# A change to a kernel

A Trainium2 kernel in Tile. Each change is traced through the code before it is run; then its result is given, and at the end why.

## The inputs

From the reference program:

~~~python
D_MODEL = 2048
BATCH = 1
SEQ = 512
DEPTH = 1
PLE_DIM = 256
RW_HEADS = 16
RW_HEAD_DIM = 64
RW_WIDTH = RW_HEADS * RW_HEAD_DIM
DECAY_LORA = 64
AAA_LORA = 64
FOX_HEADS = 16
FOX_HEAD_DIM = 64
FOX_WIDTH = FOX_HEADS * FOX_HEAD_DIM
Q_BLOCK = 128
NORM_EPS = 1e-6
GN_EPS = 64e-5
RW_COLS = 4 * RW_WIDTH + DECAY_LORA + AAA_LORA
FOX_COLS = 4 * FOX_WIDTH + FOX_HEADS
GATE_COLS = 2 * D_MODEL
N_IN = RW_COLS + FOX_COLS + GATE_COLS
kernel_name = 'hybrid_rwkv7_fox_gated_merge'
_first_inputs = setup_inputs
_narrow_inputs = setup_inputs
~~~

The reference program's inputs, by name, type and shape:

~~~text
x: float32 [1, 512, 2048]
p: float32 [1, 1, 512, 256]
norm_g: float32 [1, 2048]
w_in: float32 [1, 2048, 12432]
rw_shift_mu: float32 [1, 4224]
rw_w0: float32 [1, 1024]
rw_w_lora_up: float32 [1, 64, 1024]
rw_a0: float32 [1, 1024]
rw_a_lora_up: float32 [1, 64, 1024]
rw_k_k: float32 [1, 1024]
rw_k_a: float32 [1, 1024]
rw_r_k: float32 [1, 16, 64]
rw_ln_g: float32 [1, 1024]
rw_ln_b: float32 [1, 1024]
fox_b_f: float32 [1, 16]
w_up_rwkv: float32 [1, 1024, 2048]
w_up_fox: float32 [1, 1024, 2048]
w_out: float32 [1, 2048, 2048]
ple_proj: float32 [1, 256, 2048]
ple_gate_w: float32 [1, 2048, 2048]
ple_norm_g: float32 [1, 2048]
final_norm_g: float32 [2048]
~~~

## The kernel

This version passes the check below. Parts that the changes do not touch are left out, as marked.

~~~python
import math
from contextlib import ExitStack
import numpy as np
import concourse.bass as bass
import concourse.tile as tile
from concourse import mybir
from concourse.masks import make_identity
F32 = mybir.dt.float32
F32R = mybir.dt.float32r
AF = mybir.ActivationFunctionType
ALU = mybir.AluOpType
AX = mybir.AxisListType
PSUM = bass.MemoryType.PSUM
DRAM = bass.MemoryType.DRAM
P = 128
T = 512
D = 2048
KT = D // P
NPAIR = 8
NC = 8
C0 = math.exp(-0.5)
NORM_EPS = 1e-6
GN_EPS = 64e-5
NEG = -3.0e38
EARLY = 6
PC_NG, PC_PNG, PC_FNG = 0, 16, 32
PC_MU = 48
PC_W0, PC_A0, PC_KK, PC_KA, PC_RK = 81, 89, 97, 105, 113
PC_LNG, PC_LNB = 121, 137
PC_BF = 153
PC_N = 154
LAT = 1.0
class Tensor:
    def __init__(self, eng):
        self.eng, self.t = eng, 0.0
    def matmul(self, out, lhsT, rhs, start, stop):
        m, n = lhsT.free_size(), rhs.free_size()
        self.eng.matmul(out, lhsT, rhs, start=start, stop=stop)
        if rhs.dtype == F32R:
            self.t += max(m / 1.2, n / 2.4) + 3
        else:
            self.t += max(2 * m / 1.2, 4 * n / 2.4) + 6
    def transpose(self, out, in_, ident):
        self.eng.transpose(out, in_, ident)
        self.t += 110
class Streams:
    WAIT = "wait"
    def __init__(self, pe):
        self.pe, self.live = pe, []
    def spawn(self, gen):
        self.live.append([self.pe.t, gen])
    def drive(self, main):
        waiting = False
        while True:
# ... lines 55 to 65 left out
            try:
                waiting = next(main) == self.WAIT
            except StopIteration:
                break
        assert not self.live
def build(tc, a, out, dbg=None):
    nc = tc.nc
    ctx = ExitStack()
    dbg = dbg or {}
    v, s, g, dma = nc.vector, nc.scalar, nc.gpsimd, nc.sync
    pe = Tensor(nc.tensor)
    const = ctx.enter_context(tc.tile_pool(name="const", bufs=1))
    wp = ctx.enter_context(tc.tile_pool(name="wp", bufs=3))
    dr = ctx.enter_context(tc.tile_pool(name="dr", bufs=2, space=DRAM))
    act = ctx.enter_context(tc.tile_pool(name="act", bufs=32))
    psm = ctx.enter_context(tc.tile_pool(name="psm", bufs=2, space=PSUM))
    slabs = []
    AHEAD = 4
    made = [0]
    def plan(src, n, nk=KT, slab=8):
        ids = []
        for c in range(0, nk, slab):
            k = min(slab, nk - c)
            raw = [src[n, :, c * P : (c + k) * P], None]
            for j in range(0, k, 4):
                ids.append(len(slabs))
                slabs.append([raw, j, min(4, k - j), None])
        return ids
    def piece(i):
        while made[0] <= min(i + min(AHEAD, 1 + i), len(slabs) - 1):
            one = slabs[made[0]]
            raw, j, k, _ = one
            if raw[1] is None:
                w = raw[0].free_size()
                raw[1] = wp.tile([P, 1024], F32, tag="raw", bufs=2, name=f"raw{made[0]}")
                dma.dma_start(raw[1][:, :w], raw[0])
            n = k * P
            src = raw[1][:, j * P : j * P + n]
            hi = wp.tile([P, 512], F32R, tag="hi", bufs=5, name=f"hi{made[0]}")
            lo = wp.tile([P, 512], F32R, tag="lo", bufs=5, name=f"lo{made[0]}")
            s.copy(hi[:, :n], src)
            v.tensor_tensor(lo[:, :n], src, hi[:, :n].bitcast(F32), op=ALU.subtract)
            one[3] = (hi, lo)
            made[0] += 1
        return slabs[i][3]
    def step(ps, w, x, start, stop):
        pe.matmul(ps, w[0], x[0], start=start, stop=False)
        pe.matmul(ps, w[0], x[1], start=False, stop=False)
        pe.matmul(ps, w[1], x[0], start=False, stop=stop)
    def product(ps, ids, xs):
        n = len(xs)
        for kt in range(n):
            hi, lo = piece(ids[kt // 4])
            k = slice((kt % 4) * P, (kt % 4 + 1) * P)
            step(ps, (hi[:, k], lo[:, k]), xs[kt], kt == 0, kt == n - 1)
            yield
    def psmain(name):
        return psm.tile([P, T], F32, tag="main", name=name)
    w_lora, w_rw, w_fx, w_gate, w_up, w_out, w_pp, w_pg = [], {}, {}, {}, {}, [], [], []
    def lay_plan():
        first, second = plan(a["w_lora"], 0, slab=4), plan(a["w_mix"], 0, slab=4)
        slabs[:] = [slabs[i] for pair in zip(first, second) for i in pair]
        w_lora.extend(range(0, 8, 2))
        w_rw[0, 0] = range(1, 8, 2)
        for p in range(NPAIR):
            for i in range(4):
                if (p, i) != (0, 0):
                    w_rw[p, i] = plan(a["w_mix"], 8 * p + i)
            for i in range(4):
                w_fx[p, i] = plan(a["w_mix"], 8 * p + 4 + i)
        for n in range(KT + EARLY):
            if n < KT:
                w_gate[0, n] = plan(a["w_gate"], n)
            if n >= EARLY:
                w_up[0, n - EARLY] = plan(a["w_up_rw"], n - EARLY, 8)
        for n in range(KT):
            w_gate[1, n] = plan(a["w_gate"], KT + n)
            w_up[1, n] = plan(a["w_up_fox"], n, 8)
        for n in range(KT):
            w_out.append(plan(a["w_out"], n))
        for n in range(KT):
            if n % 4 == 0:
                w_pp.append(plan(a["w_pp"], n // 4, 8))
            w_pg.append(plan(a["w_pg"], n))
    lay_plan()
    pc = const.tile([P, PC_N], F32, name="pc")
    nc.scalar.dma_start(pc, a["pc"])
    ident = const.tile([P, P], F32, name="ident")
    make_identity(nc, ident)
    ones = const.tile([P, P], F32, name="ones")
    g.memset(ones, 1.0)
    bones = const.tile([P, P], F32, name="bones")
    g.memset(bones, 0.0)
    g.memset(bones[0:64, 0:64], 1.0)
    g.memset(bones[64:128, 64:128], 1.0)
    incl = const.tile([P, P], F32, name="incl")
    g.affine_select(out=incl, in_=ones, pattern=[[1, P]], compare_op=ALU.is_ge, fill=0.0, base=0, channel_multiplier=-1)
    sm = const.tile([P, P], F32, name="sm")
    for h in range(2):
        hs = slice(64 * h, 64 * h + 64)
        g.affine_select(out=sm[hs, 0:64], in_=ones[hs, 0:64], pattern=[[1, 64]], compare_op=ALU.is_gt, fill=0.0, base=0, channel_multiplier=-1)
        g.affine_select(out=sm[hs, 64:128], in_=ones[hs, 0:64], pattern=[[1, 64]], compare_op=ALU.is_ge, fill=0.0, base=0, channel_multiplier=-1)
    rmask = const.tile([P, NC, 64], F32, name="rmask")
    g.memset(rmask, 1.0)
    g.memset(rmask[:, :, 0:1], 0.0)
    ninit = const.tile([P, 8, 32], F32, name="ninit")
# ... lines 172 to 175 left out
    mhalf = const.tile([P, NC], F32, name="mhalf")
    g.memset(mhalf, -0.5)
    omu = const.tile([P, 33], F32, name="omu")
    v.tensor_scalar(omu, pc[:, PC_MU : PC_MU + 33], -1.0, 1.0, op0=ALU.mult, op1=ALU.add)
    hwa = const.tile([P, 16], F32, name="hwa")
    v.tensor_scalar(hwa, pc[:, PC_W0 : PC_W0 + 16], 0.5, None, op0=ALU.mult)
    omka = const.tile([P, 8], F32, name="omka")
    v.tensor_scalar(omka, pc[:, PC_KA : PC_KA + 8], -1.0, 1.0, op0=ALU.mult, op1=ALU.add)
    def rsqrt_mean(pool, ps, dst):
        m = pool.tile([P, T], F32, tag="sq", bufs=2, name="rs_m")
        y2 = pool.tile([P, T], F32, tag="sq", bufs=2, name="rs_y2")
        v.tensor_scalar(m, ps, 1.0 / D, NORM_EPS, op0=ALU.mult, op1=ALU.add)
        s.activation(dst, m, AF.Ln)
        s.activation(dst, dst, AF.Exp, scale=-0.5)
        v.tensor_tensor(y2, dst, dst, op=ALU.mult)
        v.tensor_tensor(y2, y2, m, op=ALU.mult)
        v.tensor_scalar(y2, y2, -0.5, 1.5, op0=ALU.mult, op1=ALU.add)
        v.tensor_tensor(dst, dst, y2, op=ALU.mult)
    rb = const.tile([P, T], F32, name="rb")
    la = const.tile([P, T], F32, name="la")
    lup = const.tile([P, 1024], F32, name="lup")
    cq = const.tile([P, 4, 16], F32, name="cq")
    cdr = dr.tile([16, T], F32, tag="cdr", bufs=1, name="cdr")
    ydr_rw = [dr.tile([P, T], F32, tag=f"yrw{p}", bufs=1, name=f"yrw{p}") for p in range(NPAIR)]
    ydr_fx = [dr.tile([P, T], F32, tag=f"yfx{p}", bufs=1, name=f"yfx{p}") for p in range(NPAIR)]
    sigp = ctx.enter_context(tc.tile_pool(name="sigp", bufs=2))
    mix = ExitStack()
    psx = mix.enter_context(tc.tile_pool(name="psx", bufs=1, space=PSUM))
    def shifted(pool, ps, mi, dst):
        zt = pool.tile([P, T + 1], F32, tag="zt", bufs=2, name=f"zt{mi}")
        g.memset(zt[:, 0:1], 0.0)
        v.tensor_tensor(zt[:, 1 : T + 1], ps, rb, op=ALU.mult)
        s.activation(dst, zt[:, 1 : T + 1], AF.Copy, scale=omu[:, mi : mi + 1])
        v.scalar_tensor_tensor(dst, zt[:, 0:T], pc[:, PC_MU + mi : PC_MU + mi + 1], dst, op0=ALU.mult, op1=ALU.add)
    xs = []
    small = {}
    def prelude():
        pre = ExitStack()
        xin = pre.enter_context(tc.tile_pool(name="xin", bufs=2))
        wf = xin.tile([P, 256], F32, bufs=1, name="wf")
        wfh = xin.tile([P, 256], F32R, bufs=1, name="wfh")
        wfl = xin.tile([P, 256], F32R, bufs=1, name="wfl")
# ... lines 218 to 221 left out
        acc = xin.tile([P, T], F32, bufs=1, name="acc")
        ps_l, ps_r = psmain("lora"), psmain("rw0_0")
        ps_f = psx.tile([P, T], F32, tag="A", bufs=2, name="fl")
        def load(kt):
            xt = xin.tile([P, T], F32, tag="xt", bufs=8, name=f"x{kt}")
            dma.dma_start(xt, a["xT"][kt])
            xh = act.tile([P, T], F32R, tag="b", name=f"xh{kt}")
            xl = act.tile([P, T], F32R, tag="b", name=f"xl{kt}")
# ... lines 230 to 235 left out
            else:
                sq = xin.tile([P, T], F32, tag="sq", bufs=2, name=f"sq{kt}")
                s.activation(sq, xt, AF.Square)
                g.tensor_tensor(acc, acc, sq, op=ALU.add)
        for kt in range(KT):
            while len(xs) <= min(kt + kt // 2, KT - 1):
                load(len(xs))
            if kt == 13:
                ps = psx.tile([P, T], F32, tag="A", bufs=2, name="ssq")
# ... lines 245 to 256 left out
        zf = sigp.tile([P, T], F32, tag="sg", bufs=2, name="zf")
# ... lines 258 to 261 left out
    def forget_gates():
        zf = small["zf"]
        yield 8000
        pt = psx.tile([P, 4, 16], F32, tag="A", bufs=2, name="zft")
        for i in range(4):
            pe.transpose(pt[:, i, :], zf[0:16, i * P : (i + 1) * P], ident[0:16, 0:16])
        u, e, q, w, lf = (const.tile([P, 4, 16], F32, name=f"fl_{n}") for n in "ueqwf")
        v.tensor_copy(u, pt)
        s.activation(e, u, AF.Abs)
        s.activation(e, e, AF.Exp, scale=-1.0)
        v.tensor_scalar(q, e, 2.0, None, op0=ALU.add)
        v.reciprocal(q, q)
        v.tensor_tensor(e, e, q, op=ALU.mult)
        v.tensor_tensor(q, e, e, op=ALU.mult)
        g.memset(w, 2.0 / 19)
        for n in range(17, 0, -2):
            v.tensor_tensor(w, w, q, op=ALU.mult)
            v.tensor_scalar(w, w, 2.0 / n, None, op0=ALU.add)
        v.tensor_tensor(w, w, e, op=ALU.mult)
        v.scalar_tensor_tensor(lf, u, 0.0, w, op0=ALU.min, op1=ALU.subtract)
        yield 11000
        pcq = psx.tile([P, 4, 16], F32, tag="A", bufs=2, name="pcq")
        for i in range(4):
            for j in range(i + 1):
                pe.matmul(pcq[:, i, :], incl if j == i else ones, lf[:, j, :], start=(j == 0), stop=(j == i))
        v.tensor_copy(cq, pcq)
        yield 1500
        pcr = psx.tile([16, T], F32, tag="A", bufs=2, name="pcr")
        for i in range(4):
            pe.transpose(pcr[:, i * P : (i + 1) * P], cq[:, i, :], ident)
        cr = sigp.tile([P, T], F32, tag="sg", bufs=2, name="cr")
        v.tensor_copy(cr[0:16], pcr)
        dma.dma_start(cdr, cr[0:16])
    def b2(name):
        return big.tile([P, T], F32, tag="b2", bufs=10, name=name)
    def b4(shape, name):
        return big.tile(shape, F32, tag="b4", bufs=8, name=name)
    def psa(shape, name):
        return psx.tile(shape, F32, tag="A", bufs=2, name=name)
    def c3(t):
        return t.rearrange("p (c t) -> p c t", t=64)
    def rw_mixer(p, r, k, vv, gg):
        col = lambda base: pc[:, base + p : base + p + 1]
        sg = b2(f"sg{p}")
        s.activation(sg, gg, AF.Tanh, scale=0.5)
        v.scalar_tensor_tensor(sg, sg, 1.0, gg, op0=ALU.add, op1=ALU.mult)
# ... lines 308 to 316 left out
        pw = big.tile([P, NC, 65], F32, tag="pw", bufs=1, name=f"pw{p}")
        g.memset(pw[:, :, 0:1], 1.0)
        s.activation(pw[:, :, 1:65], c3(lcs), AF.Exp, scale=-C0)
        s.activation(lcs, lcs, AF.Exp, scale=C0)
        ip = lcs
        pcs = big.tile([64, 2, NC, 1], F32, tag="pcs", bufs=2, name=f"pcs{p}")
# ... lines 323 to 326 left out
        s.activation(kr, k, AF.Copy, scale=col(PC_KK))
# ... lines 328 to 330 left out
        for c in range(NC):
            pe.matmul(pn[:, :, c], kr2[:, c * 64 : c * 64 + 64], bones[:, 0:128:64], start=True, stop=True)
        ns2 = big.tile([64, 2, NC, 1], F32, tag="ns2", bufs=2, name=f"ns2{p}")
        n2 = ns2.rearrange("p h c o -> p h (c o)")
# ... lines 335 to 344 left out
        v.tensor_tensor(bk[:, :, 0:64], c3(kr), c3(ip), op=ALU.mult)
        v.tensor_scalar(aa, aa, col(PC_KA), omka[:, p : p + 1], op0=ALU.mult, op1=ALU.add)
        v.tensor_tensor(k, k, aa, op=ALU.mult)
        v.tensor_tensor(bk[:, :, 64:128], c3(k), c3(ip), op=ALU.mult)
        v.scalar_tensor_tensor(r, r, col(PC_RK), k, op0=ALU.mult, op1=ALU.mult)
        yield 6000
        ps = psa([P, T], f"bo{p}")
        pe.matmul(ps, bones, r, start=True, stop=True)
        bv = b2(f"bv{p}")
        v.tensor_tensor(bv, ps, vv, op=ALU.mult)
        xst = b4([P, 2, NC, 64], f"xst{p}")
        xut = b4([P, 2, NC, 64], f"xut{p}")
        ps = psa([P, 4, 2, 64], f"vt{p}")
        for j in range(4):
            pe.transpose(ps[:, j], vv[:, j * P : (j + 1) * P], ident)
        for par in range(2):
            for dst in (xst, xut):
                s.copy(dst[64:128, :, par:NC:2, :].rearrange("p h j t -> p j h t"), ps[64 * par : 64 * par + 64])
        g.memset(xst[0:64, :, 0, :], 0.0)
        bkt = b4([P, NC, P], f"bkt{p}")
        for q in range(2):
            yield 1500
            ps = psa([P, 4, P], f"bkt{p}_{q}")
            for j in range(4):
                pe.transpose(ps[:, j], bk[:, 4 * q + j, :], ident)
            s.copy(bkt[:, 4 * q : 4 * q + 4, :], ps)
        ff = big.tile([P, 2, NC, P], F32, tag="ff", bufs=1, name=f"ff{p}")
        lt = b4([64, 2 * NC, 64], f"lt{p}")
        arb = b4([64, 2 * NC, 64], f"arb{p}")
        for h in range(2):
            hs = slice(64 * h, 64 * h + 64)
            s.copy(ff[0:64, h], ar[hs])
            for q in range(2):
                yield 1500
                ps = psa([P, 4, P], f"g{p}_{h}{q}")
                for j in range(4):
                    c = 4 * q + j
                    pe.matmul(ps[:, j], bk[hs, c, :], ar[hs, c, :], start=True, stop=True)
                cs = slice(8 * h + 4 * q, 8 * h + 4 * q + 4)
                v.tensor_tensor(lt[:, cs], ps[0:64, :, 0:64], ms[:, cs], op=ALU.mult)
                v.tensor_tensor(arb[:, cs], ps[0:64, :, 64:128],
# ... lines 386 to 388 left out
        ldr = dr.tile([32, 32, 32], F32, tag="ldr", name=f"ldr{p}")
        mdr = dr.tile([32, 32, 32], F32, tag="mdr", name=f"mdr{p}")
        for b in range(2):
            bs = slice(32 * b, 32 * b + 32)
            dma.dma_start(ldr[16 * b : 16 * b + 16].rearrange("c i t -> i c t"), lt[bs, :, bs])
        lr = b4([P, 32, 32], f"lr{p}")
        dma.dma_start(lr, ldr.unsqueeze(0).to_broadcast([4, 32, 32, 32]).rearrange("g q i t -> g q (i t)"))
        nn = big.tile([P, 8, 32], F32, tag="nn", bufs=1, name=f"nn{p}")
        tp = big.tile([P, 8, 32], F32, tag="tp", bufs=1, name=f"tp{p}")
        v.tensor_copy(nn, ninit)
        for j in range(31):
            m = 31 - j
            v.tensor_tensor(tp[:, :, 0:m], nn[:, :, j : j + 1].to_broadcast([P, 8, m]),
                            lr[:, j : j + 1, j + 1 : 32].to_broadcast([P, 8, m]), op=ALU.mult)
            v.tensor_tensor(nn[:, :, j + 1 : 32], nn[:, :, j + 1 : 32], tp[:, :, 0:m], op=ALU.add)
        dma.dma_start(mdr.rearrange("q (g r) t -> g q (r t)", r=8), nn.rearrange("p r t -> p (r t)"))
        mt = b4([64, 2 * NC, 64], f"mt{p}")
        g.memset(mt[32:64, :, 0:32], 0.0)
        for b in range(2):
            bs = slice(32 * b, 32 * b + 32)
            dma.dma_start(mt[bs, :, bs], mdr[16 * b : 16 * b + 16].rearrange("c i t -> i c t"))
        x3 = big.tile([64, 16, 32], F32, tag="x3", bufs=1, name=f"x3{p}")
        v.transpose(x3[0:32], mt[0:32, :, 0:32])
        yield 42000
        ps = psa([64, 16, 32], f"x3{p}")
        for i in range(16):
            pe.matmul(ps[32:64, i], lt[0:32, i, 32:64], x3[0:32, i, :], start=True, stop=True)
        s.copy(x3[32:64], ps[32:64])
        yield 1200
        ps = psa([32, 16, 32], f"x4{p}")
        for i in range(16):
            pe.matmul(ps[:, i], x3[32:64, i], mt[32:64, i, 32:64], start=True, stop=True)
        v.tensor_copy(mt[0:32, :, 32:64], ps)
        yield 1500
        py = psx.tile([P, NC, 64], F32, tag="Y", bufs=1, name=f"py{p}")
        for c in range(NC):
            pr = psx.tile([64, 2, 64], F32, tag="S", bufs=1, name=f"pr{p}_{c}")
            for h in range(2):
                pe.matmul(pr[:, h], ff[:, h, c, 0:64], xst[:, h, c, :], start=True, stop=True)
            for h in range(2):
                pe.matmul(py[64 * h : 64 * h + 64, c], ff[:, h, c, 64:128], xst[:, h, c, :], start=True, stop=False)
            rs = big.tile([64, 2, 64], F32, tag="rs", bufs=1, name=f"rs{p}_{c}")
            s.copy(rs, pr)
            yield 700
            pu = psx.tile([64, 2, 64], F32, tag="S", bufs=1, name=f"pu{p}_{c}")
            for h in range(2):
                pe.matmul(pu[:, h], mt[:, 8 * h + c, :], rs[:, h], start=True, stop=True)
            v.tensor_tensor(xut[0:64, :, c, :], pu, ns2[:, :, c, :].to_broadcast([64, 2, 64]), op=ALU.mult)
            yield 700
            for h in range(2):
                pe.matmul(py[64 * h : 64 * h + 64, c], arb[:, 8 * h + c, :], xut[0:64, h, c, :], start=False, stop=True)
            if c == NC - 1:
                break
            pS = psx.tile([64, 2, 64], F32, tag="S", bufs=1, name=f"ps{p}_{c}")
            for h in range(2):
                pe.matmul(pS[:, h], bkt[:, c, 64 * h : 64 * h + 64], xut[:, h, c, :], start=True, stop=True)
            st = big.tile([64, 2, 64], F32, tag="st", bufs=1, name=f"st{p}_{c}")
            v.tensor_tensor(st, pS, xst[0:64, :, c, :], op=ALU.add)
            v.tensor_tensor(xst[0:64, :, c + 1, :], st, pcs[:, :, c, :].to_broadcast([64, 2, 64]), op=ALU.mult)
            yield 1000
        mean = big.tile([P, NC, 1], F32, tag="mean", bufs=1, name=f"mean{p}")
        var = big.tile([P, NC], F32, tag="var", bufs=1, name=f"var{p}")
        rst = big.tile([P, NC, 1], F32, tag="rst", bufs=1, name=f"rst{p}")
        nt = big.tile([P, NC], F32, tag="nt", bufs=1, name=f"nt{p}")
        m1 = mean.rearrange("p c o -> p (c o)")
        r1 = rst.rearrange("p c o -> p (c o)")
        v.tensor_reduce(m1, py, axis=AX.X, op=ALU.add)
        v.tensor_scalar(m1, m1, 1.0 / 64, None, op0=ALU.mult)
        yc, sq = b2(f"yc{p}"), b2(f"ysq{p}")
        v.tensor_tensor(c3(yc), py, mean.to_broadcast([P, NC, 64]), op=ALU.subtract)
        s.activation(sq, yc, AF.Square)
        v.tensor_reduce(var, c3(sq), axis=AX.X, op=ALU.add)
        v.tensor_scalar(var, var, 1.0 / 64, GN_EPS, op0=ALU.mult, op1=ALU.add)
        g.tensor_tensor(r1, var, mhalf, op=ALU.pow)
        v.tensor_tensor(nt, r1, r1, op=ALU.mult)
        v.tensor_tensor(nt, nt, var, op=ALU.mult)
        v.tensor_scalar(nt, nt, -0.5, 1.5, op0=ALU.mult, op1=ALU.add)
        v.tensor_tensor(r1, r1, nt, op=ALU.mult)
        v.tensor_tensor(c3(yc), c3(yc), rst.to_broadcast([P, NC, 64]), op=ALU.mult)
        yield 8000
        ps = psa([P, 4, 2, 64], f"yt{p}")
# ... lines 470 to 479 left out
        v.scalar_tensor_tensor(yt, yt, 0.5, sg, op0=ALU.mult, op1=ALU.mult)
        dma.dma_start(ydr_rw[p], yt)
    def f2(name, bufs=None):
        return big.tile([P, T], F32, tag="f2", bufs=7, name=name)
    def psf(shape, name):
        return psx.tile(shape, F32, tag="F", bufs=1, name=name)
    def fox_mixer(p, q, k, vv, gg):
        sg = f2(f"fsg{p}")
        s.activation(sg, gg, AF.Tanh)
        v.scalar_tensor_tensor(sg, sg, 1.0, gg, op0=ALU.add, op1=ALU.mult)
        vt = f2(f"fvt{p}").rearrange("p (j d) -> p j d", d=P)
        yield 1000
        ps = psf([P, 4, P], f"fvt{p}")
# ... lines 493 to 495 left out
        po = psx.tile([P, T], F32, tag="O", bufs=1, name=f"po{p}")
        for h in range(2):
            hd = 2 * p + h
            hs = slice(64 * h, 64 * h + 64)
            cb = big.tile([P, T], F32, tag="cb", bufs=1, name=f"cb{hd}")
            dma.dma_start(cb, cdr[hd : hd + 1, :].to_broadcast([P, T]))
            yield 4000
            for i in range(4):
                n = (i + 1) * P
                dd = big.tile([P, T], F32, tag="dd", bufs=2, name=f"dd{hd}_{i}")
                g.tensor_scalar(dd[:, :n], cb[:, :n], -1.0, cq[:, i, hd : hd + 1], op0=ALU.mult, op1=ALU.add)
                g.affine_select(out=dd[:, n - P : n], in_=dd[:, n - P : n], pattern=[[-1, P]], compare_op=ALU.is_ge,
                                fill=NEG, base=0, channel_multiplier=1)
                nm = big.tile([P, 2], F32, tag="nm", bufs=4, name=f"nm{hd}_{i}")
                yield 1000
                lg = psf([P, T], f"lg{hd}_{i}")
                pe.matmul(lg[:, :n], q[hs, i * P : n], k[hs, 0:n], start=True, stop=True)
                v.tensor_tensor_reduce(dd[:, :n], lg[:, :n], dd[:, :n], -1.0, 3.4e38, op0=ALU.add, op1=ALU.min,
                                       accum_out=nm[:, 0:1])
                s.activation(dd[:, :n], dd[:, :n], AF.Exp, scale=-1.0, bias=nm[:, 0:1], accum_out=nm[:, 1:2])
                v.reciprocal(nm[:, 1:2], nm[:, 1:2])
                v.tensor_scalar(dd[:, :n], dd[:, :n], nm[:, 1:2], None, op0=ALU.mult)
                yield 2500
                ps = psf([P, 4, P], f"pT{hd}_{i}")
                for j in range(i + 1):
                    pe.transpose(ps[:, j], dd[:, j * P : (j + 1) * P], ident)
                pt = big.tile([P, 4, P], F32, tag="pt", bufs=2, name=f"pt{hd}_{i}")
                s.copy(pt[:, 0 : i + 1], ps[:, 0 : i + 1])
                yield 900
                for j in range(i + 1):
                    pe.matmul(po[hs, i * P : n], vt[:, j, hs], pt[:, j], start=(j == 0), stop=(j == i))
        y = f2(f"fy{p}")
        v.tensor_tensor(y, po, sg, op=ALU.mult)
        dma.dma_start(ydr_fx[p], y)
    def split(pool, src, name):
        hi = pool.tile([P, T], F32R, tag="b", name=f"{name}h")
        lo = pool.tile([P, T], F32R, tag="b", name=f"{name}l")
        s.copy(hi, src)
        v.tensor_tensor(lo, src, hi.bitcast(F32), op=ALU.subtract)
        return hi, lo
    def main():
        nonlocal big
        yield from prelude()
        big = mix.enter_context(tc.tile_pool(name="big", bufs=2))
        streams.spawn(forget_gates())
        for p in range(NPAIR):
            zs = []
# ... lines 543 to 553 left out
            for i in range(4):
# ... lines 555 to 561 left out
                zs.append(z)
            streams.spawn(fox_mixer(p, *zs))
        def gate(half, n, pool, tag, bufs):
            ps = psmain(f"gate{half}_{n}")
            yield from product(ps, w_gate[half, n], xs)
            sg = pool.tile([P, T], F32, tag=tag, bufs=bufs, name=f"gsg{half}_{n}")
            v.tensor_tensor(sg, ps, rb, op=ALU.mult)
            s.activation(sg, sg, AF.Sigmoid)
            sgs[half, n] = sg
        sgs, sdr = {}, []
        for n in range(EARLY):
            yield from gate(0, n, sigp, "sg", 2)
            sdr.append(dr.tile([P, T], F32, tag=f"sdr{n}", bufs=1, name=f"sdr{n}"))
            dma.dma_start(sdr[n], sgs[0, n])
        yield Streams.WAIT
        mix.close()
        if "y_rw" in dbg:
            for p in range(NPAIR):
                dma.dma_start(dbg["y_rw"][p], ydr_rw[p])
                dma.dma_start(dbg["y_fox"][p], ydr_fx[p])
        late = ctx.enter_context(tc.tile_pool(name="late", bufs=40))
        pss = ctx.enter_context(tc.tile_pool(name="pss", bufs=2, space=PSUM))
        def branch(half, ydr):
            ys = []
            for p in range(NPAIR):
                yt = late.tile([P, T], F32, tag="yin", bufs=2, name=f"yin{half}_{p}")
                dma.dma_start(yt, ydr[p])
                ys.append(split(late, yt, f"y{half}_{p}"))
            return ys
        merged = []
        ys = branch(0, ydr_rw)
        for n in range(EARLY, KT + EARLY):
            if n < KT:
                yield from gate(0, n, late, "b", 40)
            m = n - EARLY
            ps = psmain(f"up0_{m}")
            yield from product(ps, w_up[0, m], ys)
            if m < EARLY:
                sg = sigp.tile([P, T], F32, tag="sg", bufs=2, name=f"sgb{m}")
                dma.dma_start(sg, sdr[m])
            else:
                sg = sgs[0, m]
            mm = late.tile([P, T], F32, tag="b", name=f"m{m}")
            v.tensor_tensor(mm, ps, sg, op=ALU.mult)
            merged.append(mm)
        ys = branch(1, ydr_fx)
        ms = []
        for n in range(KT):
            yield from gate(1, n, sigp, "sg", 2)
            ps = psmain(f"up1_{n}")
            yield from product(ps, w_up[1, n], ys)
            sg = sgs[1, n]
            v.tensor_tensor(sg, ps, sg, op=ALU.mult)
            v.tensor_tensor(merged[n], merged[n], sg, op=ALU.add)
        if "merged" in dbg:
            for n in range(KT):
                dma.dma_start(dbg["merged"][n], merged[n])
        for n in range(KT):
            ms.append(split(act, merged[n], f"mg{n}"))
        x2d = [dr.tile([P, T], F32, tag=f"x2d{n}", bufs=1, name=f"x2d{n}") for n in range(KT)]
        acc = late.tile([P, T], F32, tag="acc", bufs=1, name="acc2")
        x3s, xg, pin = [], [], []
        def square_sum(acc, x, n):
            if n == 0:
                s.activation(acc, x, AF.Square)
                return
            sq = late.tile([P, T], F32, tag="sq", bufs=2, name=f"sq_{n}")
            s.activation(sq, x, AF.Square)
            g.tensor_tensor(acc, acc, sq, op=ALU.add)
        for n in range(KT):
            ps = psmain(f"wo{n}")
            yield from product(ps, w_out[n], ms)
            xr = late.tile([P, T], F32, tag="yin", bufs=2, name=f"xr{n}")
            dma.dma_start(xr, a["xT"][n])
            x2 = late.tile([P, T], F32, tag="b", name=f"x2_{n}")
            v.tensor_tensor(x2, ps, xr, op=ALU.add)
            gcol = pc[:, PC_PNG + n : PC_PNG + n + 1]
            hi = late.tile([P, T], F32R, tag="b", name=f"x2h{n}")
            lo = late.tile([P, T], F32R, tag="b", name=f"x2l{n}")
            s.activation(hi, x2, AF.Copy, scale=gcol)
            v.scalar_tensor_tensor(lo, x2, gcol, hi.bitcast(F32), op0=ALU.mult, op1=ALU.subtract)
            xg.append((hi, lo))
            square_sum(acc, x2, n)
            dma.dma_start(x2d[n], x2)
            if n == KT - 4:
                for i in range(2):
                    pr = late.tile([P, T], F32, tag="yin", bufs=2, name=f"pin{i}")
                    dma.dma_start(pr, a["pT"][i])
                    pin.append(split(late, pr, f"pin{i}"))
        def embedding(n):
            pp = pss.tile([P, T], F32, tag="s", name=f"pp{n}")
            hi, lo = piece(w_pp[n // 4][n % 4 // 2])
            for i in range(2):
                c = slice((n % 2 * 2 + i) * P, (n % 2 * 2 + i + 1) * P)
                step(pp, (hi[:, c], lo[:, c]), pin[i], i == 0, i == 1)
            return pp
        root = late.tile([P, 3, 4], F32, tag="root", bufs=1, name="root")
        g.memset(root, 1.0)
        rb2 = late.tile([P, T], F32, tag="rbx", bufs=1, name="rb2")
        acc3 = late.tile([P, T], F32, tag="acc3", bufs=1, name="acc3")
        pps = []
        for n in range(KT):
            x3 = act.tile([P, T], F32, tag="b", name=f"x3_{n}")
            dma.dma_start(x3, x2d[n])
            if n % 2 == 0:
                pps += [embedding(n), embedding(n + 1)]
            ps = psmain(f"pg{n}")
            yield from product(ps, w_pg[n], xg)
            if n == 0:
                pq = pss.tile([P, T], F32, tag="q", bufs=1, name="ssq2")
                pe.matmul(pq, ones, acc, start=True, stop=True)
                rsqrt_mean(late, pq, rb2)
            sg = sigp.tile([P, T], F32, tag="sg", bufs=2, name=f"psg{n}")
            v.tensor_tensor(sg, ps, rb2, op=ALU.mult)
            s.activation(sg, sg, AF.Sigmoid)
            if n == KT - 1:
                s.activation(root[:, 0, 0:1], root[:, 0, 0:1], AF.Ln)
            v.tensor_tensor(sg, pps[n], sg, op=ALU.mult)
            v.tensor_tensor(x3, x3, sg, op=ALU.add)
            if n < KT - 1:
                square_sum(acc3, x3, n)
            else:
                sq = late.tile([P, T], F32, tag="sq", bufs=2, name="sq_last")
                s.activation(sq, x3, AF.Square)
            s.activation(x3, x3, AF.Copy, scale=pc[:, PC_FNG + n : PC_FNG + n + 1])
            x3s.append(x3)
        pq = pss.tile([P, 2, 4], F32, tag="q", bufs=1, name="ssq3")
        for j, x in enumerate((acc3, sq)):
            for i in range(4):
                pe.matmul(pq[:, j, i : i + 1], x[:, i * P : (i + 1) * P], ones[:, 0:1], start=True, stop=True)
        m, r, w = root[:, 0], root[:, 1], root[:, 2]
        v.tensor_scalar(m, pq[:, 0], 1.0 / D, NORM_EPS, op0=ALU.mult, op1=ALU.add)
        v.scalar_tensor_tensor(m, pq[:, 1], 1.0 / D, m, op0=ALU.mult, op1=ALU.add)
        s.activation(r, m, AF.Ln)
        s.activation(r, r, AF.Exp, scale=-0.5)
        v.tensor_tensor(w, r, r, op=ALU.mult)
        v.tensor_tensor(w, w, m, op=ALU.mult)
        v.tensor_scalar(w, w, -0.5, 1.5, op0=ALU.mult, op1=ALU.add)
        v.tensor_tensor(r, r, w, op=ALU.mult)
        dg = late.tile([P, 4, P], F32, tag="rbx", bufs=1, name="dg")
        pb = pss.tile([P, 4, P], F32, tag="q", bufs=1, name="pb")
        for i in range(4):
            v.tensor_scalar(dg[:, i], ident, r[:, i : i + 1], None, op0=ALU.mult)
            pe.matmul(pb[:, i], ones, dg[:, i], start=True, stop=True)
        rb3 = late.tile([P, T], F32, tag="yin", bufs=2, name="rb3")
        s.copy(rb3, pb.rearrange("p i t -> p (i t)"))
        for n in range(KT):
            (g if n % 3 == 1 else v).tensor_tensor(x3s[n], x3s[n], rb3, op=ALU.mult)
            dma.dma_start(out[n], x3s[n])
        yield
    big = None
    streams = Streams(pe)
    with tc.manual_schedule(engines={mybir.EngineType.PE}):
        streams.drive(main())
    ctx.close()
def _tiles(w):
    k, n = w.shape
    return np.ascontiguousarray(w.reshape(k // P, P, n // P, P).transpose(2, 1, 0, 3)).reshape(n // P, P, k)
def _cols(x):
    return np.asarray(x).reshape(-1, P).T
def layout(i):
    f = {k: np.asarray(x) for k, x in i.items()}
# ... lines 724 to 726 left out
    for p in range(NPAIR):
        mix += [rw[:, j * 1024 + p * P : j * 1024 + (p + 1) * P] for j in range(4)]
        mix += [fx[:, j * 1024 + p * P : j * 1024 + (p + 1) * P] for j in range(4)]
    pc = np.zeros((P, PC_N), np.float32)
    def put(c, x):
        x = _cols(x)
        pc[:, c : c + x.shape[1]] = x
# ... lines 734 to 756 left out
        "w_pg": _tiles(f["ple_gate_w"][0]),
        "w_pp": _tiles(f["ple_proj"][0]).reshape(4, 4, P, 2 * P).transpose(0, 2, 1, 3).reshape(4, P, 8 * P),
    }
def kernel(**inputs):
# ... lines 761 to 764 left out
    for name, x in layout(inputs).items():
        x = np.ascontiguousarray(x)
        arrays[f"in_{name}"] = x
        aps[name] = nc.dram_tensor(f"in_{name}", x.shape, mybir.dt.from_np(x.dtype), kind="ExternalInput").ap()
    out = nc.dram_tensor("out_T", (KT, P, T), F32, kind="ExternalOutput").ap()
# ... lines 770 to 775 left out
~~~

## The check

Each version is built for the chip and then run in the instruction-level simulator with its race detector on. The run must end, and the outputs must be finite and agree with the reference within bounds. A version can fail by a data race, a semaphore race, a deadlock, NaN or inf, wrong values, a read of memory that it has not written, or a refusal by the build. The simulator fills memory that was never written with NaN and refuses most reads of bytes that still belong to an earlier tile. Tile gives a tile its slot at its first write; tiles of one tag take their slots in the order in which the code first writes them, while other ready work may be reordered; a deadlock over slots is found when the kernel is built.

## Change 1, to the kernel above

~~~diff
--- before.py
+++ after.py
@@ -22,6 +22,7 @@
 NORM_EPS = 1e-6
 GN_EPS = 64e-5
 NEG = -3.0e38
+LAST = 3
 EARLY = 6
 PC_NG, PC_PNG, PC_FNG = 0, 16, 32
 PC_MU = 48
@@ -112,8 +113,10 @@
         pe.matmul(ps, w[0], x[0], start=start, stop=False)
         pe.matmul(ps, w[0], x[1], start=False, stop=False)
         pe.matmul(ps, w[1], x[0], start=False, stop=stop)
-    def product(ps, ids, xs):
+    def product(ps, ids, xs, ts=slice(0, T)):
         n = len(xs)
+        if ts != slice(0, T):
+            xs = [(x[0][:, ts], x[1][:, ts]) for x in xs]
         for kt in range(n):
             hi, lo = piece(ids[kt // 4])
             k = slice((kt % 4) * P, (kt % 4 + 1) * P)
@@ -146,7 +149,11 @@
         for n in range(KT):
             if n % 4 == 0:
                 w_pp.append(plan(a["w_pp"], n // 4, 8))
-            w_pg.append(plan(a["w_pg"], n))
+            if n < KT - LAST:
+                w_pg.append(plan(a["w_pg"], n))
+        for half in range(2):
+            for n in range(KT - LAST, KT):
+                w_pg.append(plan(a["w_pg"], n))
     lay_plan()
     pc = const.tile([P, PC_N], F32, name="pc")
     nc.scalar.dma_start(pc, a["pc"])
@@ -279,7 +286,7 @@
             v.tensor_scalar(w, w, 2.0 / n, None, op0=ALU.add)
         v.tensor_tensor(w, w, e, op=ALU.mult)
         v.scalar_tensor_tensor(lf, u, 0.0, w, op0=ALU.min, op1=ALU.subtract)
-        yield 11000
+        yield 12000
         pcq = psx.tile([P, 4, 16], F32, tag="A", bufs=2, name="pcq")
         for i in range(4):
             for j in range(i + 1):
@@ -347,7 +354,7 @@
         v.tensor_tensor(k, k, aa, op=ALU.mult)
         v.tensor_tensor(bk[:, :, 64:128], c3(k), c3(ip), op=ALU.mult)
         v.scalar_tensor_tensor(r, r, col(PC_RK), k, op0=ALU.mult, op1=ALU.mult)
-        yield 6000
+        yield 9000
         ps = psa([P, T], f"bo{p}")
         pe.matmul(ps, bones, r, start=True, stop=True)
         bv = b2(f"bv{p}")
@@ -396,7 +403,10 @@
         nn = big.tile([P, 8, 32], F32, tag="nn", bufs=1, name=f"nn{p}")
         tp = big.tile([P, 8, 32], F32, tag="tp", bufs=1, name=f"tp{p}")
         v.tensor_copy(nn, ninit)
+        yield 12000
         for j in range(31):
+            if j % 4 == 3:
+                yield 1800
             m = 31 - j
             v.tensor_tensor(tp[:, :, 0:m], nn[:, :, j : j + 1].to_broadcast([P, 8, m]),
                             lr[:, j : j + 1, j + 1 : 32].to_broadcast([P, 8, m]), op=ALU.mult)
@@ -409,7 +419,7 @@
             dma.dma_start(mt[bs, :, bs], mdr[16 * b : 16 * b + 16].rearrange("c i t -> i c t"))
         x3 = big.tile([64, 16, 32], F32, tag="x3", bufs=1, name=f"x3{p}")
         v.transpose(x3[0:32], mt[0:32, :, 0:32])
-        yield 42000
+        yield 8500
         ps = psa([64, 16, 32], f"x3{p}")
         for i in range(16):
             pe.matmul(ps[32:64, i], lt[0:32, i, 32:64], x3[0:32, i, :], start=True, stop=True)
@@ -429,12 +439,12 @@
                 pe.matmul(py[64 * h : 64 * h + 64, c], ff[:, h, c, 64:128], xst[:, h, c, :], start=True, stop=False)
             rs = big.tile([64, 2, 64], F32, tag="rs", bufs=1, name=f"rs{p}_{c}")
             s.copy(rs, pr)
-            yield 700
+            yield 900
             pu = psx.tile([64, 2, 64], F32, tag="S", bufs=1, name=f"pu{p}_{c}")
             for h in range(2):
                 pe.matmul(pu[:, h], mt[:, 8 * h + c, :], rs[:, h], start=True, stop=True)
             v.tensor_tensor(xut[0:64, :, c, :], pu, ns2[:, :, c, :].to_broadcast([64, 2, 64]), op=ALU.mult)
-            yield 700
+            yield 900
             for h in range(2):
                 pe.matmul(py[64 * h : 64 * h + 64, c], arb[:, 8 * h + c, :], xut[0:64, h, c, :], start=False, stop=True)
             if c == NC - 1:
@@ -445,7 +455,7 @@
             st = big.tile([64, 2, 64], F32, tag="st", bufs=1, name=f"st{p}_{c}")
             v.tensor_tensor(st, pS, xst[0:64, :, c, :], op=ALU.add)
             v.tensor_tensor(xst[0:64, :, c + 1, :], st, pcs[:, :, c, :].to_broadcast([64, 2, 64]), op=ALU.mult)
-            yield 1000
+            yield 1300
         mean = big.tile([P, NC, 1], F32, tag="mean", bufs=1, name=f"mean{p}")
         var = big.tile([P, NC], F32, tag="var", bufs=1, name=f"var{p}")
         rst = big.tile([P, NC, 1], F32, tag="rst", bufs=1, name=f"rst{p}")
@@ -515,13 +525,13 @@
                 s.activation(dd[:, :n], dd[:, :n], AF.Exp, scale=-1.0, bias=nm[:, 0:1], accum_out=nm[:, 1:2])
                 v.reciprocal(nm[:, 1:2], nm[:, 1:2])
                 v.tensor_scalar(dd[:, :n], dd[:, :n], nm[:, 1:2], None, op0=ALU.mult)
-                yield 2500
+                yield 4500
                 ps = psf([P, 4, P], f"pT{hd}_{i}")
                 for j in range(i + 1):
                     pe.transpose(ps[:, j], dd[:, j * P : (j + 1) * P], ident)
                 pt = big.tile([P, 4, P], F32, tag="pt", bufs=2, name=f"pt{hd}_{i}")
                 s.copy(pt[:, 0 : i + 1], ps[:, 0 : i + 1])
-                yield 900
+                yield 1100
                 for j in range(i + 1):
                     pe.matmul(po[hs, i * P : n], vt[:, j, hs], pt[:, j], start=(j == 0), stop=(j == i))
         y = f2(f"fy{p}")
@@ -579,7 +589,7 @@
             for p in range(NPAIR):
                 dma.dma_start(dbg["y_rw"][p], ydr_rw[p])
                 dma.dma_start(dbg["y_fox"][p], ydr_fx[p])
-        late = ctx.enter_context(tc.tile_pool(name="late", bufs=40))
+        late = ctx.enter_context(tc.tile_pool(name="late", bufs=39))
         pss = ctx.enter_context(tc.tile_pool(name="pss", bufs=2, space=PSUM))
         def branch(half, ydr):
             ys = []
@@ -589,13 +599,15 @@
                 ys.append(split(late, yt, f"y{half}_{p}"))
             return ys
         merged = []
-        ys = branch(0, ydr_rw)
+        y0, y1 = branch(0, ydr_rw), None
         for n in range(EARLY, KT + EARLY):
             if n < KT:
-                yield from gate(0, n, late, "b", 40)
+                yield from gate(0, n, late, "b", 39)
             m = n - EARLY
             ps = psmain(f"up0_{m}")
-            yield from product(ps, w_up[0, m], ys)
+            yield from product(ps, w_up[0, m], y0)
+            if m == KT - 3:
+                y1 = branch(1, ydr_fx)
             if m < EARLY:
                 sg = sigp.tile([P, T], F32, tag="sg", bufs=2, name=f"sgb{m}")
                 dma.dma_start(sg, sdr[m])
@@ -604,12 +616,11 @@
             mm = late.tile([P, T], F32, tag="b", name=f"m{m}")
             v.tensor_tensor(mm, ps, sg, op=ALU.mult)
             merged.append(mm)
-        ys = branch(1, ydr_fx)
         ms = []
         for n in range(KT):
             yield from gate(1, n, sigp, "sg", 2)
             ps = psmain(f"up1_{n}")
-            yield from product(ps, w_up[1, n], ys)
+            yield from product(ps, w_up[1, n], y1)
             sg = sgs[1, n]
             v.tensor_tensor(sg, ps, sg, op=ALU.mult)
             v.tensor_tensor(merged[n], merged[n], sg, op=ALU.add)
@@ -620,7 +631,7 @@
             ms.append(split(act, merged[n], f"mg{n}"))
         x2d = [dr.tile([P, T], F32, tag=f"x2d{n}", bufs=1, name=f"x2d{n}") for n in range(KT)]
         acc = late.tile([P, T], F32, tag="acc", bufs=1, name="acc2")
-        x3s, xg, pin = [], [], []
+        xg, pin = [], []
         def square_sum(acc, x, n):
             if n == 0:
                 s.activation(acc, x, AF.Square)
@@ -649,7 +660,7 @@
                     dma.dma_start(pr, a["pT"][i])
                     pin.append(split(late, pr, f"pin{i}"))
         def embedding(n):
-            pp = pss.tile([P, T], F32, tag="s", name=f"pp{n}")
+            pp = pss.tile([P, T], F32, tag="s", bufs=4, name=f"pp{n}")
             hi, lo = piece(w_pp[n // 4][n % 4 // 2])
             for i in range(2):
                 c = slice((n % 2 * 2 + i) * P, (n % 2 * 2 + i + 1) * P)
@@ -658,57 +669,81 @@
         root = late.tile([P, 3, 4], F32, tag="root", bufs=1, name="root")
         g.memset(root, 1.0)
         rb2 = late.tile([P, T], F32, tag="rbx", bufs=1, name="rb2")
-        acc3 = late.tile([P, T], F32, tag="acc3", bufs=1, name="acc3")
-        pps = []
+        acc3 = late.tile([P, T], F32, tag="acc", bufs=1, name="acc3")
+        accs = [acc3[:, 0:256], acc3[:, 256:512]]
+        x3s, pps = [], []
         for n in range(KT):
-            x3 = act.tile([P, T], F32, tag="b", name=f"x3_{n}")
-            dma.dma_start(x3, x2d[n])
+            x3s.append(act.tile([P, T], F32, tag="b", name=f"x3_{n}"))
+            dma.dma_start(x3s[n], x2d[n])
+        def square_half(h, x, n):
+            sq = accs[h]
+            if n > 0:
+                sq = late.tile([P, 256], F32, tag="sq3", bufs=3, name=f"sq3_{n}_{h}")
+            s.activation(sq, x, AF.Square)
+            if 0 < n < KT - 1:
+                g.tensor_tensor(accs[h], accs[h], sq, op=ALU.add)
+            return sq
+        def ple(n, ids, ts):
+            w = ts.stop - ts.start
+            ps = psmain(f"pg{n}_{ts.start}")
+            yield from product(ps[:, :w], ids, xg, ts)
+            sg = sigp.tile([P, T], F32, tag="sg", bufs=2, name=f"psg{n}_{ts.start}")
+            x = x3s[n][:, ts]
+            v.tensor_tensor(sg[:, :w], ps[:, :w], rb2[:, ts], op=ALU.mult)
+            s.activation(sg[:, :w], sg[:, :w], AF.Sigmoid)
+            if n == KT - 1:
+                s.activation(root[:, 0, 0:1], root[:, 0, 0:1], AF.Ln)
+            v.tensor_tensor(sg[:, :w], pps[n][:, ts], sg[:, :w], op=ALU.mult)
+            v.tensor_tensor(x, x, sg[:, :w], op=ALU.add)
+            for h in range(2):
+                if ts.start <= 256 * h < ts.stop:
+                    small["sq", h] = square_half(h, x3s[n][:, 256 * h : 256 * h + 256], n)
+            s.activation(x, x, AF.Copy, scale=pc[:, PC_FNG + n : PC_FNG + n + 1])
+        def final(h):
+            pq = pss.tile([P, 2, 2], F32, tag="q", bufs=1, name=f"ssq3{h}")
+            for j, x in enumerate((accs[h], small["sq", h])):
+                for i in range(2):
+                    pe.matmul(pq[:, j, i : i + 1], x[:, i * P : (i + 1) * P], ones[:, 0:1], start=True, stop=True)
+            m, r, w = (root[:, i, 2 * h : 2 * h + 2] for i in range(3))
+            v.tensor_scalar(m, pq[:, 0], 1.0 / D, NORM_EPS, op0=ALU.mult, op1=ALU.add)
+            v.scalar_tensor_tensor(m, pq[:, 1], 1.0 / D, m, op0=ALU.mult, op1=ALU.add)
+            s.activation(r, m, AF.Ln)
+            s.activation(r, r, AF.Exp, scale=-0.5)
+            v.tensor_tensor(w, r, r, op=ALU.mult)
+            v.tensor_tensor(w, w, m, op=ALU.mult)
+            v.tensor_scalar(w, w, -0.5, 1.5, op0=ALU.mult, op1=ALU.add)
+            v.tensor_tensor(r, r, w, op=ALU.mult)
+            dg = late.tile([P, 2, P], F32, tag="dg", bufs=1, name=f"dg{h}")
+            for i in range(2):
+                v.tensor_scalar(dg[:, i], ident, r[:, i : i + 1], None, op0=ALU.mult)
+            yield 5000
+            pb = pss.tile([P, 2, P], F32, tag="q", bufs=1, name=f"pb{h}")
+            for i in range(2):
+                pe.matmul(pb[:, i], ones, dg[:, i], start=True, stop=True)
+            rb3 = late.tile([P, T], F32, tag="yin", bufs=2, name=f"rb3{h}")[:, 0:256]
+            s.copy(rb3, pb.rearrange("p i t -> p (i t)"))
+            for n in range(KT):
+                x = x3s[n][:, 256 * h : 256 * h + 256]
+                (g if n % 3 == 1 else v).tensor_tensor(x, x, rb3, op=ALU.mult)
+                dma.dma_start(out[n, :, 256 * h : 256 * h + 256], x)
+        def last_norm(h):
+            yield 3000 if h == 0 else 0
+            yield from final(h)
+        for n in range(KT - LAST):
             if n % 2 == 0:
                 pps += [embedding(n), embedding(n + 1)]
-            ps = psmain(f"pg{n}")
-            yield from product(ps, w_pg[n], xg)
+            yield from ple(n, w_pg[n], slice(0, T))
             if n == 0:
                 pq = pss.tile([P, T], F32, tag="q", bufs=1, name="ssq2")
                 pe.matmul(pq, ones, acc, start=True, stop=True)
                 rsqrt_mean(late, pq, rb2)
-            sg = sigp.tile([P, T], F32, tag="sg", bufs=2, name=f"psg{n}")
-            v.tensor_tensor(sg, ps, rb2, op=ALU.mult)
-            s.activation(sg, sg, AF.Sigmoid)
-            if n == KT - 1:
-                s.activation(root[:, 0, 0:1], root[:, 0, 0:1], AF.Ln)
-            v.tensor_tensor(sg, pps[n], sg, op=ALU.mult)
-            v.tensor_tensor(x3, x3, sg, op=ALU.add)
-            if n < KT - 1:
-                square_sum(acc3, x3, n)
-            else:
-                sq = late.tile([P, T], F32, tag="sq", bufs=2, name="sq_last")
-                s.activation(sq, x3, AF.Square)
-            s.activation(x3, x3, AF.Copy, scale=pc[:, PC_FNG + n : PC_FNG + n + 1])
-            x3s.append(x3)
-        pq = pss.tile([P, 2, 4], F32, tag="q", bufs=1, name="ssq3")
-        for j, x in enumerate((acc3, sq)):
-            for i in range(4):
-                pe.matmul(pq[:, j, i : i + 1], x[:, i * P : (i + 1) * P], ones[:, 0:1], start=True, stop=True)
-        m, r, w = root[:, 0], root[:, 1], root[:, 2]
-        v.tensor_scalar(m, pq[:, 0], 1.0 / D, NORM_EPS, op0=ALU.mult, op1=ALU.add)
-        v.scalar_tensor_tensor(m, pq[:, 1], 1.0 / D, m, op0=ALU.mult, op1=ALU.add)
-        s.activation(r, m, AF.Ln)
-        s.activation(r, r, AF.Exp, scale=-0.5)
-        v.tensor_tensor(w, r, r, op=ALU.mult)
-        v.tensor_tensor(w, w, m, op=ALU.mult)
-        v.tensor_scalar(w, w, -0.5, 1.5, op0=ALU.mult, op1=ALU.add)
-        v.tensor_tensor(r, r, w, op=ALU.mult)
-        dg = late.tile([P, 4, P], F32, tag="rbx", bufs=1, name="dg")
-        pb = pss.tile([P, 4, P], F32, tag="q", bufs=1, name="pb")
-        for i in range(4):
-            v.tensor_scalar(dg[:, i], ident, r[:, i : i + 1], None, op0=ALU.mult)
-            pe.matmul(pb[:, i], ones, dg[:, i], start=True, stop=True)
-        rb3 = late.tile([P, T], F32, tag="yin", bufs=2, name="rb3")
-        s.copy(rb3, pb.rearrange("p i t -> p (i t)"))
-        for n in range(KT):
-            (g if n % 3 == 1 else v).tensor_tensor(x3s[n], x3s[n], rb3, op=ALU.mult)
-            dma.dma_start(out[n], x3s[n])
-        yield
+        while len(pps) < KT:
+            pps.append(embedding(len(pps)))
+        for h in range(2):
+            for i in range(LAST):
+                yield from ple(KT - LAST + i, w_pg[KT - LAST + h * LAST + i], slice(256 * h, 256 * h + 256))
+            streams.spawn(last_norm(h))
+        yield Streams.WAIT
     big = None
     streams = Streams(pe)
     with tc.manual_schedule(engines={mybir.EngineType.PE}):
~~~

### Trace

1. Hunks in order.
- `LAST = 3`: a new constant.
- `product` gains `ts`, a column slice of each `xs` pair.
- `lay_plan`: `w_pg` has 13 full plans, then 2 x 3 plans for n = 13..15, 19 entries.
- `yield` values change in `forget_gates`, `rw_mixer` and `fox_mixer`; new yields enter the 31-step loop.
- `late` goes from 40 to 39 bufs, and the `gate(0, ...)` tag "b" follows.
- `branch(1, ydr_fx)` moves into the first loop at m = 13 (tags "yin", "b").
- `pp` tag "s" in PSUM gets `bufs=4`.
- `acc3` moves to tag "acc" with `bufs=1`, shared with `acc2`; the `x3s` loads are hoisted.
- New `square_half` (tag "sq3"), `ple`, `final` (tags "q", "dg", "yin") and `last_norm`.
- The final loops: the `rb2` computation now stands after `ple(0, ...)`.

2. Weight plan. The indices `13 + h*3 + i` run 13..15 for h = 0 and 16..18 for h = 1, matching the append order. `w_pp[3]` is planned at n = 12, before `w_pg[12]`, and has pieces A (embeddings 12, 13) and B (14, 15). At n = 12, `piece(A)` makes pieces up to A+4, which is B and three pieces of `w_pg[12]`: five tiles in five "hi" slots. Embeddings 14 and 15 now read B after `ple(12)`. Does B survive? `ple(12)` calls `piece` up to index B+4, which makes pieces up to B+8. B holds one slot while the others pass through four. At kt = 0, `piece(B+1)` makes up to B+5. The split of B+5 runs on ScalarE and VectorE and needs the slot of B+1, freed after TensorE's kt 0..3 matmuls, which do not wait on B+5. With slots taken from a free pool this does not form a cycle. It narrows the lookahead and stays a secondary suspicion.

3. PSUM banks after `mix.close()`: "main" 2, "s" 4, "q" 1, a total of 7 of 8. Live `pp` tiles at the end are pp13, pp14 and pp15, held through both halves, with pp12 freed after `ple(12)`: at most 4. This fits.

4. Tag "b" in `late`, 39 slots, at m = 13 (n = 19). y0 holds 16 tiles, because it is still read at m = 14 and 15. merged m0..m12 holds 13. `sgs[0,13..15]` holds 3. That is 32, leaving 7. `branch(1)` writes 16 more tiles, for 48, and `mm` m13 comes after them in code order. By the rule on first writes within a tag, m13 is first written after all 16 y1 tiles. The eighth y1 tile needs a release. y0 is released only after `up0_15`, and `sgs[0,13]` only after mm13. `up0_14` takes the second "main" slot, but `up0_15` needs the slot of `up0_13`, which is freed by `v.tensor_tensor(mm, ps, sg, ...)` for m13. So y1 tile 8 waits for y0, y0 waits for `up0_15`, `up0_15` waits for mm13, and mm13 waits for y1 tile 16. This is a cycle.

5. Recheck of the counts in step 4. `split(late, yt, ...)` makes `hi` and `lo` with `tag="b"`, two per pair over 8 pairs, so 16 per branch. `gate(0, n, late, "b", 39)` runs for n = 6..15, and each tile is consumed at m = n, so at m = 13 the tiles 13, 14 and 15 remain. merged tiles live until the `ms` split. In the passing code the peak in this loop comes at n = 15 (m = 9): 16 + 7 gate tiles (9..15) + 10 merged = 33. After the loop, y0 is dead and 16 + 16 = 32, under 40. The new need at mm13 is 16 + 16 + 13 + 3 + 1 = 49 against 39. Can any y0 tile be freed early? `product(ps, w_up[0, 15], y0)` reads all eight pairs, so none can. Could `up0_15` get a bank another way? Tag "main" has 2 slots: `up0_13` is read by mm13, `up0_14` by mm14, and both need a "b" slot written after y1. Nothing else among the 32 frees before mm13. The deadlock over slots is certain and is found at build.

6. `rb2`. The only writer is `rsqrt_mean(late, pq, rb2)`, traced after `yield from ple(0, w_pg[0], slice(0, T))`. Inside `ple(0)`, `v.tensor_tensor(sg[:, :w], ps[:, :w], rb2[:, ts], op=ALU.mult)` reads `rb2` before any write of it. In the passing code the write stood between `product` and this read. Now the first access is a read of a tile that has no slot and no data. This is a certain fault: an unwritten read, or a refusal while tracing. The Trainium skill does not say how the builder treats it.

7. Tag "acc", one slot. `acc3` is first written in `ple(0)` by `s.activation(sq, x, AF.Square)` with `sq = accs[h]`. That needs `acc2` released, and its last reader is `pe.matmul(pq, ones, acc, ...)`. That matmul follows the pg0 matmuls on TensorE and depends on nothing from the square. The Trainium skill page "PSUM — Partial Sum Buffer" states that the ScalarE queue is strict FIFO, but Tile places the square in that queue once the slot is free. No cycle arises here, unless the read of `rb2` is tied to the later write.

8. Hoisted `x3s` loads. `act` "b" has 32 slots, held by `ms` (32 tiles) until `wo15` ends. The 16 loads take slots after that, and they read `x2d[n]` written earlier. Closed.

9. `square_half` and `final`. n = 0 writes `accs[h]` directly, n = 1..14 add, and n = 15 leaves `small["sq", h]`, read at j = 1 in `final`. "sq3" has 3 slots: sq3_15_0 is held until `final(0)`, leaving two for half 1. The extra `Ln` on `root[:, 0, 0:1]` at n = 15 runs again for h = 1 and can land between the write of `m` and its reads in `final(0)`, depending on stream order. The deciding lines of `drive` are left out. The shapes match: `pq[:, 0]` is [P, 2], `pb` is 256 columns, `rb3` is 256 columns. The GpSimd multiply uses SBUF operands only.

10. New yields change the interleave of the mixers and their single-slot tags. That order is set in `drive`, which is partly left out, so no finding rests on it.

11. Ranking. The slot cycle on `late` "b" (steps 4 and 5) is certain, stands earlier in the program than the `rb2` read, and is found when the kernel is built, before any simulation could report the unwritten read of step 6. A refusal of the `rb2` read during tracing could come earlier, but that rests on unknown builder behaviour. The forecast is a deadlock found at build.

Verdict before the run: it deadlocks (chance of passing: 2 in 100).

### Result

The version deadlocked.

~~~text
DeadlockException: Deadlock detected!
Tile y1_3l_11645 (needed by I-11647, InstTensorTensor from kernel.py::544) is waiting for a slot of tag 'b' of pool 'late' (bufs=39); all of that tag's slots are held by gsg0_13_11220, gsg0_14_11329, gsg0_15_11438, m0_10485, m10_11513, m11_11550, m12_11587, m1_10596, m2_10707, m3_10818, m4_10929, m5_11040, m6_11149, m7_11258, m8_11367, m9_11476, y0_0h_10330, y0_0l_10331, y0_1h_10336, y0_1l_10337, y0_2h_10342, y0_2l_10343, y0_3h_10348, y0_3l_10349, y0_4h_10354, y0_4l_10355, y0_5h_10360, y0_5l_10361, y0_6h_10366, y0_6l_10367, y0_7h_10372, y0_7l_10373, y1_0h_11626, y1_0l_11627, y1_1h_11632, y1_1l [cut]
Tile yin1_5_11654 (needed by I-11655, InstDMACopy from kernel.py::598) is waiting for a slot of tag 'yin' of pool 'late' (bufs=2); all of that tag's slots are held by yin1_3_11642, yin1_4_11648.
Tile up0_15_11711 (needed by I-11718, InstMatmult from kernel.py::39) is waiting for a slot of tag 'main' of pool 'psm' (bufs=2); all of that tag's slots are held by up0_13_11589, up0_14_11674.
Tile raw362_11783 (needed by I-11784, InstDMACopy from kernel.py::102) is waiting for a slot of tag 'raw' of pool 'wp' (bufs=2); all of that tag's slots are held by raw358_11712, raw360_11749.
Tile hi359_11730 (needed by I-11732, InstTensorCopy from kernel.py::107) is waiting for a slot of tag 'hi' of pool 'wp' (bufs=5); all of that tag's slots are held by hi354_11592, hi355_11608, hi356_11677, hi357_11693, hi358_11714.
If the tiles on a line above must be live at the same time, raise bufs= for their tag or give some of them another tag.
  line 805, in kernel: with tile.TileContext(nc) as tc:
~~~

## Trying a fix

Steps 4 and 5 found this: y1_3l is their eighth y1 tile of tag 'b' (39 slots), and up0_15 waits behind up0_13 and up0_14. Moving branch(1) to m = 15, after up0_15, breaks the cycle. Step 6's unwritten rb2 read is mended inside ple.

~~~diff
--- before.py
+++ after.py
@@ -607,5 +607,5 @@
             ps = psmain(f"up0_{m}")
             yield from product(ps, w_up[0, m], y0)
-            if m == KT - 3:
+            if m == KT - 1:
                 y1 = branch(1, ydr_fx)
             if m < EARLY:
@@ -688,4 +688,8 @@
             ps = psmain(f"pg{n}_{ts.start}")
             yield from product(ps[:, :w], ids, xg, ts)
+            if n == 0:
+                pq = pss.tile([P, T], F32, tag="q", bufs=1, name="ssq2")
+                pe.matmul(pq, ones, acc, start=True, stop=True)
+                rsqrt_mean(late, pq, rb2)
             sg = sigp.tile([P, T], F32, tag="sg", bufs=2, name=f"psg{n}_{ts.start}")
             x = x3s[n][:, ts]
@@ -734,8 +738,4 @@
                 pps += [embedding(n), embedding(n + 1)]
             yield from ple(n, w_pg[n], slice(0, T))
-            if n == 0:
-                pq = pss.tile([P, T], F32, tag="q", bufs=1, name="ssq2")
-                pe.matmul(pq, ones, acc, start=True, stop=True)
-                rsqrt_mean(late, pq, rb2)
         while len(pps) < KT:
             pps.append(embedding(len(pps)))
~~~

At m = 15 the last reads of y0 precede y1 and need no m15, so 16 y0 slots come free; 16 y1, 16 merged and one gate tile make 33 of 39. rb2 is written before its first read, and acc2 is read before acc3 takes its slot. The remaining risk is the order of final(0) against the second half, and the mixers' new yields, both resting on left-out lines; the printed costs favour a pass. Chance of passing: 86 in 100.

The patched version passed the check.

The run confirms that the patched version passes the check; it was not run on a chip. The patch cures the fault for the check. `branch(1, ydr_fx)` now stands two iterations later than the change placed it: after the last `product` that reads y0, and ahead only of the last `mm` multiply. So this hunk's early placement is almost wholly given up, while the other hunks of the change stay, apart from the place of the `rb2` computation. No run tested the move of `rsqrt_mean(late, pq, rb2)` into `ple` alone, so the need for it rests on the code.

## Why change 1 failed

The deciding rule comes from the check's description: tiles of one tag are first written in the order of the code. So the `mm` tile that frees the "main" slot for `up0_15` stood behind all of y1.

Before the change, `ys = branch(1, ydr_fx)` stood after the loop, where every read of y0 was already traced and none of them waited on a y1 tile.

On a chip. The build stops while the instructions are being ordered, so no program exists and nothing reaches a chip.

The trace in hindsight. Steps 4 and 5 decided it, and their counts hold.

Step 9 is false in "can land between the write of `m` and its reads in `final(0)`". No yield stands between that write and the last read, `v.tensor_tensor(w, w, m, op=ALU.mult)`, so the `Ln` is traced before or after them, whatever `drive` does.

The first result settles the doubt of steps 6 and 11: tracing did not refuse the `rb2` read, since the build went on to the ordering of instructions. What that read would do when run stays untested, because the patched version writes `rb2` first.

Step 2 is misleading in treating the held piece B as new ("now read B after `ple(12)`"). In the original kernel, `if n % 2 == 0: pps += [embedding(n), embedding(n + 1)]` read B at n = 14, after the products of both `w_pg[12]` and `w_pg[13]`, and that kernel passed.

To carry over. When a prefetch that allocates many tiles of a shared tag moves into a loop, count that tag's live tiles at the new point against `bufs`. If they do not fit, check whether the uses that would release the held tiles wait, directly or through a slot of another tag, on a later tile of the same tag. Here they waited through a PSUM slot.
